# A change to a kernel

A Trainium2 kernel in Tile for eight cores. Each change is traced through the code before it is run; then its result is given, and at the end why.

## The inputs

From the reference program:

~~~python
D_MODEL = 1024
BATCH = 1
SEQ = 256
DEPTH = 2
HEAD_DIM = 64
A_HEADS = 4
MOBA_BLOCK = 256
MOBA_TOPK = 3
MOBA_Q_CHUNK = 128
B_HEADS = 8
B_KV_HEADS = 2
WINDOW = 128
C_HEADS = 4
SB_Q_BLOCK = 128
MEM_LEN = 256
X_HEADS = 4
X_HEAD_DIM = 128
D_FF = 2816
N_EXPERTS = 8
TOP_K = 2
D_FF_EXPERT = 3584
ROPE_THETA = 10000.0
EPS = 1e-6
N_BRANCH = 3
A_W = A_HEADS * HEAD_DIM
B_QW = B_HEADS * HEAD_DIM
B_KVW = B_KV_HEADS * HEAD_DIM
C_W = C_HEADS * HEAD_DIM
X_W = X_HEADS * X_HEAD_DIM
IN_W = 3 * A_W + B_QW + 2 * B_KVW + 3 * C_W + N_BRANCH * D_MODEL
N_DENSE = (DEPTH + 1) // 2
N_MOE = DEPTH // 2
kernel_name = "hybrid_moba_swa_stickbreak_gated_moe"
F32 = jnp.float32
_drawn_inputs = setup_float32
def setup_float32(seed: int = 0) -> dict:
    key = jax.random.key(0)
    ks = jax.random.split(key, 24)
    def w(k, shape, fan_in):
        return jax.random.normal(k, shape, F32) * (fan_in ** -0.5)
    def gain(k, shape):
        return 1.0 + 0.02 * jax.random.normal(k, shape, F32)
    return {
        "x": jax.random.normal(ks[0], (BATCH, SEQ, D_MODEL), F32),
        "mem": jax.random.normal(ks[1], (BATCH, MEM_LEN, D_MODEL), F32),
        "norm_mix": gain(ks[2], (DEPTH, D_MODEL)),
        "w_in": w(ks[3], (DEPTH, D_MODEL, IN_W), D_MODEL),
        "w_proj_a": w(ks[4], (DEPTH, A_W, D_MODEL), A_W),
        "w_proj_b": w(ks[5], (DEPTH, B_QW, D_MODEL), B_QW),
        "w_proj_c": w(ks[6], (DEPTH, C_W, D_MODEL), C_W),
        "w_mix_out": w(ks[7], (DEPTH, D_MODEL, D_MODEL), D_MODEL),
        "sinks": 0.5 * jax.random.normal(ks[8], (DEPTH, B_HEADS), F32),
        "norm_cross": gain(ks[9], (DEPTH, D_MODEL)),
        "norm_mem": gain(ks[10], (DEPTH, D_MODEL)),
        "w_xq": w(ks[11], (DEPTH, D_MODEL, X_W), D_MODEL),
        "w_xkv": w(ks[12], (DEPTH, D_MODEL, 2 * X_W), D_MODEL),
        "w_xo": w(ks[13], (DEPTH, X_W, D_MODEL), X_W),
        "norm_ffn": gain(ks[14], (DEPTH, D_MODEL)),
        "ffn_gate": w(ks[15], (N_DENSE, D_MODEL, D_FF), D_MODEL),
        "ffn_up": w(ks[16], (N_DENSE, D_MODEL, D_FF), D_MODEL),
        "ffn_down": w(ks[17], (N_DENSE, D_FF, D_MODEL), D_FF),
        "moe_router": w(ks[18], (N_MOE, D_MODEL, N_EXPERTS), D_MODEL),
        "moe_gate": w(ks[19], (N_MOE, N_EXPERTS, D_MODEL, D_FF_EXPERT), D_MODEL),
        "moe_up": w(ks[20], (N_MOE, N_EXPERTS, D_MODEL, D_FF_EXPERT), D_MODEL),
        "moe_down": w(ks[21], (N_MOE, N_EXPERTS, D_FF_EXPERT, D_MODEL), D_FF_EXPERT),
        "final_norm": gain(ks[22], (D_MODEL,)),
    }
def setup_float32(seed=0):
    import zlib
    import numpy as np
    out = dict(_drawn_inputs(seed))
    spreads = {}
    factors = {'sinks': 4.112,
     'norm_cross': 4.447,
     'norm_mem': 2.782,
     'final_norm': 7.996,
     'norm_ffn': 2.719}
    for name, (base, spread) in spreads.items():
        noise = np.random.default_rng([zlib.crc32(name.encode()), seed]).standard_normal(out[name].shape)
        drawn = base * np.exp(spread * noise) if base else spread * noise
        out[name] = jnp.asarray(drawn.astype(out[name].dtype))
    for name, factor in factors.items():
        out[name] = (out[name] * factor).astype(out[name].dtype)
    return out
def setup_inputs():
    return {k: jnp.asarray(v).astype(jnp.bfloat16) for k, v in setup_float32(0).items()}
~~~

## The kernel

This version passes the check below. Parts that the changes do not touch are left out, as marked.

~~~python
import numpy as np
import concourse.bass as bass
from concourse import mybir
BF = mybir.dt.bfloat16
F32 = mybir.dt.float32
F16 = mybir.dt.float16
ACT = mybir.ActivationFunctionType
OP = mybir.AluOpType
AX = mybir.AxisListType
GROUPS = [list(range(8))]
EPS = 1e-6
NEG = -1e30
# ... lines 13 to 23 left out
def make_consts():
# ... lines 25 to 28 left out
    half = 32
    inv = 10000.0 ** (-np.arange(half, dtype=np.float32) / half)
# ... lines 31 to 37 left out
    rope = np.concatenate([ctab * qs, stab * qs], axis=1)
# ... lines 39 to 50 left out
    return ident, perm, rope, masks, mb
def kernel(tc, ins, outs):
    nc = tc.nc
    import ml_dtypes
    ident, perm, rope, masks, mb = make_consts()
    d_ip = nc.inline_tensor(np.concatenate([ident, perm], axis=1).astype(np.float16), name="c_ip")
    d_rope = nc.inline_tensor(rope, name="c_rope")
# ... lines 58 to 62 left out
    d_mb = nc.inline_tensor(mb.astype(ml_dtypes.bfloat16), name="c_mb")
    V, S, G, PE, SP = nc.vector, nc.scalar, nc.gpsimd, nc.tensor, nc.sync
    sp_pid = nc.sync.partition_id()
    sp_half = nc.sync.snap(sp_pid % 2)
    sp_h2 = nc.sync.snap(sp_pid // 2)
    sp_h4 = nc.sync.snap(sp_pid // 4)
    pe_half = nc.tensor.snap(nc.tensor.partition_id() % 2)
# ... lines 70 to 75 stand in the diff
        wp = es.enter_context(tc.sbuf_pool(name="wp", bufs=1))
        ap = es.enter_context(tc.sbuf_pool(name="ap", bufs=1))
        pp = es.enter_context(tc.psum_pool(name="pp", bufs=1))
        banks = list(range(8))
        turn = [0]
        def ps(name="ps", bank=None):
            if bank is None:
                bank = banks[turn[0] % len(banks)]
                turn[0] += 1
            return pp.tile([128, 512], F32, name=name, tag="b%d" % bank)
# ... lines 86 to 95 left out
        x_tok = ap.tile([32, 1024], BF, name="x_tok", tag="mm")
# ... lines 97 to 99 left out
        I16, PERM = ip[:, 0:128], ip[:, 128:256]
        A = nc.scalar
        grow = cp.tile([72, 128], BF, name="grow")
        for i, nm in enumerate(("norm_mix", "norm_cross", "norm_mem", "norm_ffn")):
            A.dma_start(out=grow[16 * i:16 * i + 16, :], in_=ins[nm].rearrange("l (k p) -> (l k) p", p=128))
        A.dma_start(out=grow[64:72, :], in_=ins["final_norm"].rearrange("(k p) -> k p", p=128))
        W = {}
        def alloc_layer(l):
            W["qkv", l] = wt_([128, 8, 9, 64], "wqkv%d" % l, 0)
            W["gate", l] = wt_([128, 8, 384], "wgate%d" % l, 9216)
            W["proj", l] = wt_([128, 8, 1024], "wproj%d" % l, 16384)
# ... lines 111 to 114 left out
        def q_qkv(l, order):
# ... lines 116 to 119 left out
            for j in order:
                job(lambda j=j: wdma(W["qkv", l][:, :, j, :], w[:, :, bass.ds(offs[j], 64)]))
        def q_gate(l):
            w = ins["w_in"][l].rearrange("(k p) n -> p k n", p=128)
            for h in range(4):
                job(lambda h=h: wdma(W["gate", l][:, 2 * h:2 * h + 2], w[:, 2 * h:2 * h + 2, bass.ds(2304 + sp_pid * 384, 384)]))
        def q_rows(key, l, src, k0, kn, step):
            v = src.rearrange("(k p) n -> p k n", p=128)
            for k in range(0, kn, step):
                job(lambda k=k: wdma(W[key, l][:, k0 + k:k0 + k + step], v[:, k:k + step, :]))
# ... lines 130 to 139 left out
        def q_xkv(l):
            src = ins["w_xkv"][l].rearrange("(k p) n -> p k n", p=128)
            for i in range(2):
                job(lambda i=i: wdma(W["xkv", l][:, :, i, :], src[:, :, bass.ds(512 * i + sp_h2 * 128, 128)]))
        alloc_layer(0)
        rp = cp.tile([128, 2, 256], F32, name="rp")
        mk = cp.tile([128, 512], BF, name="mk")
        mbt = [cp.tile([128, 386], BF, name="mb%d" % l) for l in range(2)]
        mem_tok = ap.tile([128, 2, 1024], BF, name="mem_tok", tag="rec")
        q_qkv(0, (2, 3, 0, 1, 4, 5, 6, 7, 8))
        A.dma_start(out=rp[:], in_=d_rope[:].rearrange("p (a n) -> p a n", a=2))
# ... lines 151 to 164 left out
        for i, nm in enumerate(("ffn_gate", "ffn_up")):
# ... lines 166 to 176 left out
        def q_moe(i):
            c, w = i // 3, i % 3
            cs = slice(c * 512, (c + 1) * 512)
            if w == 2:
                src = ins["moe_down"][0, 0, cs, :].rearrange("(k p) n -> p k n", p=128)
                for h in range(4):
                    job(lambda h=h: wdma(mw[i][:, h:h + 1], src[:, h:h + 1]))
            else:
                src = ins[("moe_gate", "moe_up")[w]][0, 0, :, cs].rearrange("(k p) n -> p k n", p=128)
# ... lines 186 to 193 left out
        islot = cp.tile([128, 2], F32, name="islot")
        G.iota(islot[:], pattern=[[128, 2]], base=0, channel_multiplier=1, allow_small_or_imprecise_dtypes=True)
        ones = cp.tile([128, 128], BF, name="ones")
        V.memset(ones[:], 1.0)
        ones32 = cp.tile([128, 128], F32, name="ones32")
        V.memset(ones32[:], 1.0)
# ... lines 200 to 203 left out
        obuf = cp.tile([128, 8, 2, 32], F16, name="obuf")
        G.memset(obuf[:], 0.0)
        cbuf = cp.tile([128, 8, 32], F16, name="cbuf")
        G.memset(cbuf[:], 0.0)
        pgn = ps("pgn")
        PE.matmul(pgn[:, 0:72], grow[:], I16[0:72, 0:72], start=True, stop=True)
        gn = cp.tile([128, 9, 8], F32, name="gn")
        V.tensor_copy(gn[:].rearrange("p a b -> p (a b)"), pgn[:, 0:72])
        gains = {nm: gn[:, 2 * i:2 * i + 2, :] for i, nm in enumerate(("norm_mix", "norm_cross", "norm_mem", "norm_ffn"))}
# ... lines 213 to 218 left out
        def exchange2(d1, s1, p1, d2, s2, p2):
            with tc.collective(replica_groups=GROUPS, shared_outs=[d1, d2], sems=2) as cc:
                r1, r2 = cc.sems
                i1 = cc.remote_dma_broadcast_einops(d1, s1, remote_sem=r1, **p1)
                i2 = cc.remote_dma_broadcast_einops(d2, s2, remote_sem=r2, **p2)
                cc.wait_inc(r1, i1, acquire=[d1])
                cc.wait_inc(r2, i2, acquire=[d2])
        GATHER = dict(repeat="R p f -> S p R f")
        A2A = dict(rearrange="R p S f -> S p R f")
        def allgather(dst, src):
            exchange(dst, src, repeat="R p f -> S p R f")
        def alltoall(dst, src):
            exchange(dst, src, rearrange="R p S f -> S p R f")
        def square(xt, tag):
            sq = ap.tile([128, 8, 32], BF, name="sq" + tag, tag="sq")
            S.activation(sq[:], xt, ACT.Square)
            return sq
        def rstd_from(sq, tag, mul=1.0):
            p = ps()
            for k in range(8):
                PE.matmul(p[0:32, 0:1], sq[:, k, :], ones[:, 0:1], start=(k == 0), stop=(k == 7))
            v = ap.tile([32, 1], F32, name="v" + tag, tag="v")
# ... lines 241 to 256 stand in the diff
            for m in range(2):
                i = V.tensor_copy(hp[:, :, m * 128:(m + 1) * 128].rearrange("p k (r t) -> p k r t", t=32),
                              h4[:, 4 * m:4 * m + 4].rearrange("p r k t -> p k r t"))
            return hp, i
        def transpose_in(tok, tag):
            p = ps()
            for k in range(8):
                PE.matmul(p[:, k * 32:(k + 1) * 32], tok[:, k * 128:(k + 1) * 128], I16[0:32, 0:32], start=True, stop=True)
            t = cp.tile([128, 8, 32], F32, name="xT" + tag, tag="xres", bufs=2)
            V.tensor_copy(t[:].rearrange("p k t -> p (k t)"), p[:, 0:256])
# ... lines 267 to 272 stand in the diff
        hall = ap.tile([128, 8, 8, 32], F16, name="hall", tag="hall")
        allgather(hall[:].rearrange("p r k t -> p r (k t)"), flat(h))
        mem = {}
        kv = {}
        def mem_prep():
            mT = cp.tile([128, 8, 256], BF, name="mT")
            for k2 in range(4):
                p = ps("pmT")
                for i in range(2):
                    for m in range(2):
                        PE.matmul(p[:, i * 256 + m * 128:i * 256 + (m + 1) * 128], mem_tok[:, m, (k2 * 2 + i) * 128:(k2 * 2 + i + 1) * 128], I16, start=True, stop=True)
                S.copy(mT[:, k2 * 2:k2 * 2 + 2, :].rearrange("p a b -> p (a b)"), p[:, 0:512])
            msq = ap.tile([128, 8, 256], BF, name="msq", tag="send")
            S.activation(msq[:], mT[:], ACT.Square)
            pms = ps("pms")
            for m in range(2):
                for k in range(8):
                    PE.matmul(pms[:, m:m + 1], msq[:, k, m * 128:(m + 1) * 128], ones[:, 0:1], start=(k == 0), stop=(k == 7))
            rv = ap.tile([128, 2], F32, name="rvm", tag="rvm")
            V.tensor_scalar(rv[:], pms[:, 0:2], 1.0 / 1024, EPS, OP.mult, OP.add)
            rmem = cp.tile([128, 258], F32, name="rmem")
            G.tensor_tensor(rmem[:, 256:258], rv[:], pw[:, 0:2], OP.pow)
            rdg = ap.tile([128, 2, 128], F32, name="rdg", tag="th")
            pmr = ps("pmr")
            for m in range(2):
                V.tensor_scalar(rdg[:, m, :], I16, rmem[:, 256 + m:257 + m], None, OP.mult)
                PE.matmul(pmr[:, m * 128:(m + 1) * 128], ones32[:], rdg[:, m, :], start=True, stop=True)
            V.tensor_copy(rmem[:, 0:256], pmr[:, 0:256])
            mem["T"], mem["r"] = mT, rmem
        def mem_split(l):
            mT = mem["T"]
            mhi = ap.tile([128, 8, 256], BF, name="mhi%d" % l, tag="mhi")
            mlo = ap.tile([128, 8, 256], BF, name="mlo%d" % l, tag="mlo")
            for k in range(8):
                g = gains["norm_mem"][:, l, k:k + 1]
                S.activation(mhi[:, k], mT[:, k], ACT.Copy, scale=g)
                V.scalar_tensor_tensor(mlo[:, k], mT[:, k], g, mhi[:, k], OP.mult, OP.subtract)
            mem["hi"], mem["lo"] = mhi, mlo
        def mem_mm(l):
            wkv = W["xkv", l]
            rmem = mem["r"]
            mhi, mlo = mem["hi"], mem["lo"]
            p = ps()
            for i, z in enumerate((mhi, mlo)):
# ... lines 317 to 319 left out
            V.tensor_tensor(kx[:], p[:, 0:256], rmem[:, 0:256], OP.mult)
            vx = cp.tile([128, 2, 128], F16, name="vx%d" % l)
            p2 = ps()
            for m in range(2):
                for i, z in enumerate((mhi, mlo)):
                    for k in range(8):
                        PE.matmul(p2[:, m * 128:(m + 1) * 128], z[:, k, m * 128:(m + 1) * 128], wkv[:, k, 1, :], start=(i == 0 and k == 0), stop=(i == 1 and k == 7))
                S.activation(vx[:, m, :], p2[:, m * 128:(m + 1) * 128], ACT.Copy, scale=rmem[:, 256 + m:257 + m])
            return kx, vx
        def split_gain(xt, g, tag):
            xg = ap.tile([128, 8, 32], F32, name="xs" + tag, tag="xg")
            V.tensor_tensor(xg[:], xt[:], g.unsqueeze(2).to_broadcast([128, 8, 32]), OP.mult)
            hi = ap.tile([128, 8, 32], BF, name="xhi" + tag, tag="xhi")
            S.copy(hi[:], xg[:])
            lo = ap.tile([128, 8, 32], BF, name="xlo" + tag, tag="xlo")
            V.tensor_tensor(lo[:], xg[:], hi[:], OP.subtract)
            return xg, hi, lo
        dm = cp.tile([128, 1], F32, name="dm")
        def dummy(f, src):
            S.activation(dm[0:src.shape[0]], src, f)
        def softmax_T(p, lo, hi, keytiles, tag, bank, scale=1.0):
            n = hi - lo
            nm = ap.tile([128, 1], F32, name="nm" + tag, tag="nm" + tag)
            V.tensor_reduce(nm[:], p[:, lo:hi], AX.X, OP.max, negate=True)
            e = ap.tile([128, n], F16, name="e" + tag, tag="e" + tag)
            sm = ap.tile([128, 1], F32, name="sm" + tag, tag="sm" + tag)
            S.activation(e[:], p[:, lo:hi], ACT.Exp, bias=nm[:], scale=1.0, accum_out=sm[:])
            rv = ap.tile([128, 1], F32, name="rv" + tag, tag="rv" + tag)
            V.reciprocal(rv[:], sm[:])
            dg = ap.tile([128, 128], F16, name="dg" + tag, tag="dg" + tag)
            V.tensor_scalar(dg[:], I16, rv[:], None, OP.mult)
            for i in range(keytiles):
                PE.matmul(bank[:, i * 128:(i + 1) * 128], e[:, i * 128:(i + 1) * 128], dg[:], start=True, stop=True)
        def mixer(l, hall, xt):
            wqkv, wgate = W["qkv", l], W["gate", l]
            def hT(k):
                return hall[:, :, k, :]
            def qk(j, name):
                p = ps(name)
# ... lines 359 to 455 stand in the diff
            for kt in range(2):
                i = V.tensor_tensor(ac[0:64, kt], o4[0:64, kt, 0], o4[0:64, kt, 1], OP.add)
                V.tensor_tensor(ac[64:128, kt], o4[0:64, kt, 2], o4[0:64, kt, 3], OP.add)
            o2 = orec[:].rearrange("p (kt r) j t -> p kt r j t", r=2)
            S.copy(bt[0:64], o2[64:128, :, 0, 0, :])
# ... lines 461 to 483 stand in the diff
                for k in range(8):
                    PE.matmul(pm[:, j * 32:(j + 1) * 32], wmix[:, k, j * 128:(j + 1) * 128], m16[:, k, :], start=(k == 0), stop=(k == 7))
            xn = cp.tile([128, 8, 32], F32, name="xm%d" % l, tag="xres", bufs=2)
            V.tensor_tensor(flat(xn), flat(xt), pm[:, 0:256], OP.add)
            return xn
        def cross(l, xt):
# ... lines 490 to 503 stand in the diff
            qr = ap.tile([128, 8, 32], F32, name="qr", tag="qr")
            alltoall(qr[:], qs[:].rearrange("p h r t -> p (h r) t"))
            if l == 0:
                kv[0] = mem_mm(0)
            kx, vx = kv[l]
            qx = ap.tile([128, 128], F32, name="qx", tag="qx")
            i = V.tensor_copy(qx[:].rearrange("p (r t) -> p r t", t=32), qr[:, bass.ds(v_half * 4, 4), :])
            hook("qr", l, i)
            L = ps("Lx")
            PE.matmul(L[:, 0:256], qx[:], kx[:], start=True, stop=True)
            t = ps("tx")
            softmax_T(L, 0, 256, 2, "x", t[:, 0:256])
# ... lines 516 to 519 left out
            po = ps("pox")
            for i in range(2):
                PE.matmul(po[:, 0:128], vx[:, i, :], pxT[:, i, :], start=(i == 0), stop=(i == 1))
            V.tensor_copy(cbuf[:, bass.ds(v_half * 4, 4), :], po[:, 0:128].rearrange("p (s t) -> p s t", t=32))
# ... lines 524 to 527 left out
            i = V.tensor_tensor(co[:], c2[:, :, 0, :], c2[:, :, 1, :], OP.add)
            hook("crec", l, i)
            wo = W["wo", l]
            pm = ps("pwo")
            for j in range(8):
                for k in range(4):
                    PE.matmul(pm[:, j * 32:(j + 1) * 32], wo[:, k, j * 128:(j + 1) * 128], co[:, k, :], start=(k == 0), stop=(k == 3))
            xn = cp.tile([128, 8, 32], F32, name="xc%d" % l, tag="xres", bufs=2)
            V.tensor_tensor(flat(xn), flat(xt), pm[:, 0:256], OP.add)
            return xn
        def reduce_add(send, xt, name):
# ... lines 539 to 544 stand in the diff
                PE.matmul(p[:, 0:256], I16, rec[:, r, :], start=(r == 0), stop=(r == 7))
            xn = cp.tile([128, 8, 32], F32, name=name, tag="xres", bufs=2)
            i = V.tensor_tensor(flat(xn), flat(xt), p[:, 0:256], OP.add)
            hook("rec", name, i)
            return xn
        def ffn(xt):
            hf = ap.tile([128, 8, 32], F16, name="hf", tag="h")
            norm(xt[:], gains["norm_ffn"][:, 0, :], hf[:], "f0")
            fa = ap.tile([128, 8, 8, 32], F16, name="fa", tag="hall")
            allgather(fa[:].rearrange("p r k t -> p r (k t)"), flat(hf))
            hid = ap.tile([128, 3, 256], F16, name="hid", tag="mm")
            for f in range(3):
                n = 128 if f < 2 else 96
                p = ps("pf")
                for u in range(2):
                    for k in range(8):
                        i = PE.matmul(p[0:n, u * 256:(u + 1) * 256], wfg[:, k, u, f * 128:f * 128 + n], fa[:, :, k, :], start=(k == 0), stop=(k == 7))
                        if f == u == k == 0:
                            hook("fa", 0, i)
                sl = ap.tile([128, 256], F32, name="sl", tag="tg", bufs=2)
# ... lines 565 to 571 stand in the diff
                for i in range(2):
                    j = jj * 2 + i
                    for f in range(3):
                        n = 128 if f < 2 else 96
                        PE.matmul(p[:, i * 256:(i + 1) * 256], wfd[0:n, f, j * 128:(j + 1) * 128], hid[0:n, f, :], start=(f == 0), stop=(f == 2))
                dst = send[:, :, jj * 2:jj * 2 + 2, :].rearrange("p s j t -> p j s t")
                src = p[:, 0:512].rearrange("p (j s t) -> p j s t", j=2, t=32)
                if jj % 2 == 0:
                    V.tensor_copy(dst, src)
                else:
                    S.copy(dst, src)
            return reduce_add(send, xt, "xf0")
        def moe(xt):
            pf = [ps("pf%d" % i, bank=i) for i in range(3)]
            for t in pf:
                V.memset(t[:], 0.0)
# ... lines 588 to 601 stand in the diff
            V.max(mx[:], lg[:])
            df = ap.tile([32, 1], F32, name="df", tag="df")
            V.tensor_scalar(df[:], mx[:, 0:1], mx[:, 1:2], rt2[:], OP.subtract, OP.mult)
            th = ap.tile([32, 1], F32, name="th2", tag="th2")
            S.activation(th[:], df[:], ACT.Tanh, scale=0.5)
            is1 = ap.tile([32, 8], F32, name="is1", tag="is1")
            V.tensor_scalar(is1[:], lg[:], mx[:, 0:1], -0.5, OP.is_ge, OP.add)
            V.tensor_scalar(is1[:], is1[:], th[:], 0.5, OP.mult, OP.add)
            wt = ap.tile([32, 8], F32, name="wt", tag="wt")
            V.scalar_tensor_tensor(wt[:], lg[:], mx[:, 1:2], is1[:], OP.is_ge, OP.mult)
            wrec = ap.tile([32, 8], F32, name="wrec", tag="wrec")
            dummy(ACT.Silu, th[:])
            exchange2(fa[:].rearrange("p r k t -> p r (k t)"), flat(hf), GATHER, wrec[:].unsqueeze(2), wt[:].unsqueeze(2), A2A)
            hp, i = repack(fa, "f1")
            hook("fam", 1, i)
            htok = ap.tile([128, 2, 1024], BF, name="htok", tag="mhi")
            for m in range(2):
                for q in range(2):
                    p = ps("ptk")
                    for k in range(4):
                        PE.matmul(p[:, k * 128:(k + 1) * 128], hp[:, 4 * q + k, m * 128:(m + 1) * 128], I16, start=True, stop=True)
                    dst = htok[:, m, q * 512:(q + 1) * 512]
                    if q:
                        S.copy(dst, p[:])
                    else:
                        V.tensor_copy(dst, p[:])
            acc = [ps("acc%d" % i, bank=4 + i) for i in range(4)]
            banks[:] = [3]
            sel = ap.tile([32, 8], F32, name="sel", tag="sel")
            V.tensor_scalar(sel[:], wrec[:], 0.0, None, OP.is_gt)
            cum = ap.tile([32, 8], F32, name="cum", tag="cum")
            V.tensor_tensor_scan(cum[:], sel[:], sel[:], 0.0, OP.add, OP.bypass)
            tot = ap.tile([32, 1], F16, name="tot", tag="tot")
            V.tensor_copy(tot[:], cum[:, 7:8])
            pc = ps("pc")
# ... lines 637 to 641 left out
            V.scalar_tensor_tensor(off[:], sel[:], -999.0, cum[:], OP.mult, OP.add)
            pos = ap.tile([32, 8], F16, name="pos", tag="pos")
            V.tensor_scalar(pos[:], off[:], pc[0:32, 0:1], 998.0, OP.add, OP.add)
            for r in range(4):
                PE.matmul(pc[:, 8:10], shift[:, 96 - 32 * r:224 - 32 * r], pos[:, r:r + 5:4], start=(r == 0), stop=(r == 3))
# ... lines 647 to 652 left out
            for m in range(2):
                V.tensor_scalar(P[:, m, :], iota[:], psl[:, m:m + 1], None, OP.is_equal)
            X = ap.tile([128, 8, 256], BF, name="X", tag="mlo")
            for q in range(4):
# ... lines 657 to 660 left out
                dst = X[:, 2 * q:2 * q + 2, :].rearrange("p a b -> p (a b)")
                if q % 2:
                    S.copy(dst, acc[q][:])
# ... lines 664 to 667 left out
            def spread(v, name):
                d = ap.tile([32, 8, 32], F16, name="d" + name, tag="dgw")
                V.tensor_tensor(d[:], I16[0:32, 0:32].unsqueeze(1).to_broadcast([32, 8, 32]), v[:].unsqueeze(2).to_broadcast([32, 8, 32]), OP.mult)
                p = ps("p" + name)
                PE.matmul(p[:, 0:256], ones16[0:32, :], d[:], start=True, stop=True)
                t = ap.tile([128, 256], F32, name=name, tag={"wb": "qs", "pb": "qr"}[name])
# ... lines 674 to 683 stand in the diff
                    hids[c] = ap.tile([128, 4, 256], BF, name="hidm", tag="hidm", bufs=2)
                p = pf[(4 * c + f) % 3]
                for ui in range(2):
                    for k in range(8):
                        PE.matmul(sh(p[:, ui * 256:(ui + 1) * 256]), mw[3 * c + ui][:, k, f * 128:(f + 1) * 128], sh(X[:, k, :]), start=(k == 0), stop=(k == 7))
                sl = ap.tile([128, 256], F32, name="sl", tag="tg", bufs=2)
                S.activation(sl[:], p[:, 0:256], ACT.Silu)
                V.tensor_tensor(hids[c][:, f, :], sl[:], p[:, 256:512], OP.mult)
            def down(c, f):
                for j in range(8):
                    PE.matmul(sh(acc[j // 2][:, (j % 2) * 256:(j % 2) * 256 + 256]), mw[3 * c + 2][:, f, j * 128:(j + 1) * 128], sh(hids[c][:, f, :]),
                              start=(c == 0 and f == 0 and j % 2 == 0), stop=(c == 6 and f == 3), skip_group_check=True)
            for F in range(30):
                if F < 28:
                    up(F // 4, F % 4)
                    if F % 4 == 3:
                        for i in (F // 4 * 3, F // 4 * 3 + 1):
# ... lines 701 to 706 stand in the diff
                        moe_alloc(F // 4 * 3 - 1 + 15)
                        q_moe(F // 4 * 3 - 1 + 15)
            y = ap.tile([128, 8, 256], F16, name="y", tag="hp")
            for q in range(4):
                dst = y[:, 2 * q:2 * q + 2, :].rearrange("p a b -> p (a b)")
                if q % 2:
                    S.copy(dst, acc[q][:])
                else:
                    V.tensor_copy(dst, acc[q][:])
            banks[:] = list(range(8))
            yt = ap.tile([128, 2, 1024], F16, name="yt", tag="mhi")
            for q in range(2):
                for m in range(2):
                    p = ps("pyt")
                    for k in range(4):
                        PE.matmul(p[:, k * 128:(k + 1) * 128], y[:, 4 * q + k, m * 128:(m + 1) * 128], I16, start=True, stop=True)
                    dst = yt[:, m, q * 512:(q + 1) * 512]
                    if m:
                        S.copy(dst, p[:])
# ... lines 726 to 728 left out
            for jj in range(4):
                p = ps("psc")
                for i in range(2):
                    j = 2 * jj + i
                    for m in range(2):
                        PE.matmul(p[:, i * 256:(i + 1) * 256], yt[:, m, j * 128:(j + 1) * 128], PT[:, m, :], start=(m == 0), stop=(m == 1))
                dst = send[:, :, jj * 2:jj * 2 + 2, :].rearrange("p s j t -> p j s t")
                src = p[:].rearrange("p (j s t) -> p j s t", j=2, t=32)
                if jj % 2:
                    S.copy(dst, src)
# ... lines 739 to 745 left out
        def hook(name, l, inst):
            pass
        moes(0, 1)
        xt = mixer(0, hall, x0)
# ... lines 750 to 763 left out
        hall1 = ap.tile([128, 8, 8, 32], F16, name="hall1", tag="hall")
        allgather(hall1[:].rearrange("p r k t -> p r (k t)"), flat(h1))
# ... lines 766 to 772 left out
        p = ps("pout")
        for k in range(8):
            j, i = k // 2, k % 2
            PE.matmul(p[32 * j:32 * j + 32, i * 128:(i + 1) * 128], yf[:, k, :], I16, start=True, stop=True, tile_position=(0, 32 * j))
# ... lines 777 to 782 left out
~~~

## The check

Each version is built for the chip and then run in the instruction-level simulator with its race detector on. The run must end, and the outputs must be finite and agree with the reference within bounds. A version can fail by a data race, a semaphore race, a deadlock, NaN or inf, wrong values, a read of memory that it has not written, or a refusal by the build. The simulator fills memory that was never written with NaN and refuses most reads of bytes that still belong to an earlier tile. Tile gives a tile its slot at its first write; tiles of one tag take their slots in the order in which the code first writes them, while other ready work may be reordered; a deadlock over slots is found when the kernel is built. The race detector takes semaphore waits and drains, with what follows from them, as order. Queue order serves between TensorE's matmuls and transposes, except in the row-tile case below; on another engine it does not order a compute instruction's write after an earlier compute instruction's read, whatever the distance. It also counts as data races, when nothing orders them, two engines on one PSUM bank and 32-partition quadrant, reads included; two matmuls from different row tiles of one tiling mode into one bank and quadrant; and two Pool instructions in which different Q7 cores both read or both write the same 16 partitions, the cores being counted from each operand's start partition. A wait on an engine's compute instruction covers its earlier compute instructions. Most reads of SBUF or PSUM bytes last written under another tensor's name are refused, padding included.

## Change 1, to the kernel above

~~~diff
--- before.py
+++ after.py
@@ -70,6 +70,7 @@
     v_pid = nc.vector.partition_id()
     v_half = nc.vector.snap(v_pid % 2)
     a_pid = nc.scalar.partition_id()
+    a_half = nc.scalar.snap(a_pid % 2)
     from contextlib import ExitStack
     with ExitStack() as es:
         cp = es.enter_context(tc.sbuf_pool(name="cp", bufs=1))
@@ -241,16 +242,18 @@
             V.tensor_scalar(v[:], p[0:32, 0:1], mul / 1024, mul * EPS, OP.mult, OP.add)
             r = ap.tile([32, 1], F32, name="r" + tag, tag="r")
             G.tensor_tensor(r[:], v[:], pw[0:32, 0:1], OP.pow)
-            dg = ap.tile([32, 32], F32, name="rd" + tag, tag="rd")
-            V.tensor_scalar(dg[:], I16[0:32, 0:32], r[:], None, OP.mult)
-            p2 = ps()
-            PE.matmul(p2[:, 0:32], ones32[0:32, :], dg[:], start=True, stop=True)
-            return r, p2[:, 0:32]
+            def finish():
+                dg = ap.tile([32, 32], F32, name="rd" + tag, tag="rd")
+                V.tensor_scalar(dg[:], I16[0:32, 0:32], r[:], None, OP.mult)
+                p2 = ps()
+                PE.matmul(p2[:, 0:32], ones32[0:32, :], dg[:], start=True, stop=True)
+                return p2[:, 0:32]
+            return r, finish
         def norm(xt, g, out, tag):
             sq = square(xt, tag)
             xg = ap.tile([128, 8, 32], F32, name="xg" + tag, tag="xg")
             V.tensor_tensor(xg[:], xt, g.unsqueeze(2).to_broadcast([128, 8, 32]), OP.mult)
-            _, r = rstd_from(sq, tag)
+            r = rstd_from(sq, tag)[1]()
             V.tensor_tensor(out, xg[:], r.unsqueeze(1).to_broadcast([128, 8, 32]), OP.mult)
         def repack(h4, tag):
             hp = ap.tile([128, 8, 256], F16, name="hp" + tag, tag="hp")
@@ -267,6 +270,7 @@
             return t
         def flat(t):
             return t[:].rearrange("p a b -> p (a b)")
+        es.enter_context(tc.manual_schedule(engines={mybir.EngineType.PE, mybir.EngineType.Activation, mybir.EngineType.DVE}))
         x0 = transpose_in(x_tok, "x")
         h = ap.tile([128, 8, 32], F16, name="h", tag="h")
         norm(x0[:], gains["norm_mix"][:, 0, :], h[:], "m0")
@@ -359,97 +363,137 @@
                 for k in range(8):
                     PE.matmul(p[:, 0:256], wqkv[:, k, j:j + 2, :], hT(k), start=(k == 0), stop=(k == 7))
                 return p
-            def rope_of(p, tag, qdst, kdst, half):
-                cs = ap.tile([128, 2, 256], F16, name="cs" + tag, tag="cs" + tag)
-                V.tensor_tensor(cs[:, 0, :], p[:, 0:256], rp[:, 0, :], OP.mult)
-                V.tensor_tensor(cs[:, 1, :], p[:, 0:256], rp[:, 1, :], OP.mult)
-                p2 = ps("rope" + tag)
-                PE.matmul(p2[:, 0:256], I16, cs[:, 0, :], start=True, stop=False)
-                PE.matmul(p2[:, 0:256], PERM, cs[:, 1, :], start=False, stop=True)
-                S.copy(kdst, p2[64:128, 0:256])
-                if half:
-                    V.tensor_copy(qdst, p2[0:64, bass.ds(v_half * 128, 128)])
-                else:
-                    V.tensor_copy(qdst, p2[0:64, 0:256])
             qA = ap.tile([64, 128], F16, name="qA", tag="qA")
             kA = ap.tile([64, 256], F16, name="kA", tag="kA")
             qB = ap.tile([64, 256], F16, name="qB", tag="qB")
             kB = ap.tile([64, 256], F16, name="kB", tag="kB")
             qC = ap.tile([64, 128], F16, name="qC", tag="qC")
             kC = ap.tile([64, 256], F16, name="kC", tag="kC")
-            pB = qk(2, "pB")
-            rope_of(pB, "B", qB[:], kB[:], False)
-            pA = qk(0, "pA")
-            rope_of(pA, "A", qA[:], kA[:], True)
-            pC = qk(4, "pC")
-            V.tensor_scalar(qC[:], pC[0:64, bass.ds(v_half * 128, 128)], 0.125, None, OP.mult)
-            S.copy(kC[:], pC[64:128, 0:256])
-            hp, ri = repack(hall, "m%d" % l)
-            hook("hall", l, ri)
-            pv = ps("pv")
-            for m in range(2):
-                for k in range(8):
-                    PE.matmul(pv[:, m * 192:(m + 1) * 192], hp[:, k, m * 128:(m + 1) * 128], wqkv[:, k, 6:9, :], start=(k == 0), stop=(k == 7))
             vv = ap.tile([128, 2, 192], F16, name="vv", tag="vv")
-            S.copy(vv[:].rearrange("p a b -> p (a b)"), pv[:, 0:384])
-            LB = ps("LB")
-            PE.matmul(LB[:, 0:386], I16, mbt[l][:], start=True, stop=False)
-            PE.matmul(LB[:, 0:128], qB[:, 0:128], kB[:, 0:128], start=False, stop=False)
-            PE.matmul(LB[:, 129:385], qB[:, 128:256], kB[:, 0:256], start=False, stop=True)
-            LA = ps("LA")
-            PE.matmul(LA[:, 0:256], I16, mk[:, 0:256], start=True, stop=False)
-            PE.matmul(LA[:, 0:256], qA[:], kA[:], start=False, stop=True)
-            LC = ps("LC")
-            PE.matmul(LC[:, 0:256], I16, mk[:, 256:512], start=True, stop=False)
-            PE.matmul(LC[:, 0:256], qC[:], kC[:], start=False, stop=True)
             gsend = ap.tile([128, 8, 3, 32], F16, name="gsend", tag="gsend")
-            def gate(j):
+            pT = ap.tile([128, 7, 128], F16, name="pT", tag="pT")
+            sc = ap.tile([128, 257], F32, name="sc", tag="sc")
+            tgs = {}
+            def gate_mm(j):
                 p = ps("pg")
                 for k in range(8):
                     PE.matmul(p[:, 0:256], wgate[:, k, j * 128:(j + 1) * 128], hT(k), start=(k == 0), stop=(k == 7))
-                tg = ap.tile([128, 256], F32, name="tg", tag="tg", bufs=2)
-                S.activation(tg[:], p[:, 0:256], ACT.Tanh, scale=0.5)
-                V.tensor_scalar(gsend[:, :, j, :], tg[:].rearrange("p (s t) -> p s t", t=32), 0.5, 0.5, OP.mult, OP.add)
-            pT = ap.tile([128, 7, 128], F16, name="pT", tag="pT")
-            t1 = ps("t1")
-            softmax_T(LB, 0, 129, 1, "b0", t1[:, 0:128])
-            softmax_T(LB, 129, 386, 2, "b1", t1[:, 128:384])
-            V.tensor_copy(pT[:, 0:3, :].rearrange("p a b -> p (a b)"), t1[:, 0:384])
-            gate(0)
-            t2 = ps("t2")
-            softmax_T(LA, 0, 256, 2, "a", t2[:, 0:256])
-            gate(1)
+                tgs[j] = p
+            def gate_act(j):
+                p = tgs[j]
+                tgs[j] = ap.tile([128, 256], F32, name="tg", tag="tg", bufs=2)
+                S.activation(tgs[j][:], p[:, 0:256], ACT.Tanh, scale=0.5)
+            def gate_out(j):
+                V.tensor_scalar(gsend[:, :, j, :], tgs[j][:].rearrange("p (s t) -> p s t", t=32), 0.5, 0.5, OP.mult, OP.add)
+            def rope_cs(p, tag):
+                cs = ap.tile([128, 2, 256], F16, name="cs" + tag, tag="cs" + tag)
+                V.tensor_tensor(cs[:, 0, :], p[:, 0:256], rp[:, 0, :], OP.mult)
+                V.tensor_tensor(cs[:, 1, :], p[:, 0:256], rp[:, 1, :], OP.mult)
+                return cs
+            def rope_mm(cs, tag):
+                p2 = ps("rope" + tag)
+                PE.matmul(p2[:, 0:256], I16, cs[:, 0, :], start=True, stop=False)
+                PE.matmul(p2[:, 0:256], PERM, cs[:, 1, :], start=False, stop=True)
+                return p2
+            LB, LA, LC = ps("LB", 5), ps("LA", 6), ps("LC", 7)
+            banks[:] = [0, 1, 2, 3, 4]
+            turn[0] = 0
+            PE.matmul(LB[:, 0:386], I16, mbt[l][:], start=True, stop=False)
+            PE.matmul(LA[:, 0:256], I16, mk[:, 0:256], start=True, stop=False)
+            PE.matmul(LC[:, 0:256], I16, mk[:, 256:512], start=True, stop=False)
+            V.memset(sc[:, 256:257], 1.0)
+            hp, _ = repack(hall, "m%d" % l)
+            pB = qk(2, "pB")
+            csB = rope_cs(pB, "B")
+            pC = qk(4, "pC")
+            S.copy(kC[:], pC[64:128, 0:256])
+            S.mul(qC[:], pC[0:64, bass.ds(a_half * 128, 128)], 0.125)
+            pA = qk(0, "pA")
+            csA = rope_cs(pA, "A")
+            PE.matmul(LC[:, 0:256], qC[:], kC[:], start=False, stop=True)
             th = ap.tile([128, 256], F32, name="th", tag="th")
             S.activation(th[:], LC[:, 0:256], ACT.Tanh, scale=0.5)
+            rB = rope_mm(csB, "B")
+            S.copy(kB[:], rB[64:128, 0:256])
+            S.copy(qB[:], rB[0:64, 0:256])
+            pv = ps("pv")
+            def v_mm(m):
+                for k in range(8):
+                    PE.matmul(pv[:, m * 192:(m + 1) * 192], hp[:, k, m * 128:(m + 1) * 128], wqkv[:, k, 6:9, :], start=(k == 0), stop=(k == 7))
+            v_mm(0)
             kp = ap.tile([128, 256], F32, name="kp", tag="kp")
             V.tensor_scalar(kp[:], th[:], -0.5, 0.5, OP.mult, OP.add)
-            sc = ap.tile([128, 257], F32, name="sc", tag="sc")
-            V.memset(sc[:, 256:257], 1.0)
+            rA = rope_mm(csA, "A")
+            S.copy(kA[:], rA[64:128, 0:256])
+            V.tensor_copy(qA[:], rA[0:64, bass.ds(v_half * 128, 128)])
+            PE.matmul(LB[:, 0:128], qB[:, 0:128], kB[:, 0:128], start=False, stop=False)
+            PE.matmul(LB[:, 129:385], qB[:, 128:256], kB[:, 0:256], start=False, stop=True)
+            parts = {"b0": (LB, 0, 129), "b1": (LB, 129, 386), "a": (LA, 0, 256)}
+            nm, e, sm, dg = {}, {}, {}, {}
+            def sm_max(t):
+                L, lo, hi = parts[t]
+                nm[t] = ap.tile([128, 1], F32, name="nm" + t, tag="nm" + t)
+                V.tensor_reduce(nm[t][:], L[:, lo:hi], AX.X, OP.max, negate=True)
+            def sm_exp(t):
+                L, lo, hi = parts[t]
+                e[t] = ap.tile([128, hi - lo], F16, name="e" + t, tag="e" + t)
+                sm[t] = ap.tile([128, 1], F32, name="sm" + t, tag="sm" + t)
+                S.activation(e[t][:], L[:, lo:hi], ACT.Exp, bias=nm[t][:], scale=1.0, accum_out=sm[t][:])
+            def sm_diag(t):
+                rv = ap.tile([128, 1], F32, name="rv" + t, tag="rv" + t)
+                V.reciprocal(rv[:], sm[t][:])
+                dg[t] = ap.tile([128, 128], F16, name="dg" + t, tag="dg" + t)
+                V.tensor_scalar(dg[t][:], I16, rv[:], None, OP.mult)
+            sm_max("b0")
+            sm_max("b1")
+            v_mm(1)
+            PE.matmul(LA[:, 0:256], qA[:], kA[:], start=False, stop=True)
+            sm_max("a")
+            sm_exp("b0")
+            sm_exp("b1")
             V.tensor_tensor_scan(sc[:, 255::-1], kp[:, ::-1], kp[:, ::-1], 1.0, OP.mult, OP.bypass)
+            sm_exp("a")
+            gate_mm(0)
+            S.copy(vv[:].rearrange("p a b -> p (a b)"), pv[:, 0:384])
+            gate_act(0)
+            sm_diag("b0")
+            sm_diag("b1")
             wC = ap.tile([128, 256], F16, name="wC", tag="wC")
             V.tensor_tensor(wC[:], sc[:, 1:257], sc[:, 0:256], OP.subtract)
+            sm_diag("a")
+            t1, t2 = ps("t1"), ps("t2")
+            PE.matmul(t1[:, 0:128], e["b0"][:, 0:128], dg["b0"][:], start=True, stop=True)
+            for i in range(2):
+                PE.matmul(t1[:, 128 + i * 128:256 + i * 128], e["b1"][:, i * 128:(i + 1) * 128], dg["b1"][:], start=True, stop=True)
             for i in range(2):
                 PE.matmul(t2[:, 256 + i * 128:384 + i * 128], wC[:, i * 128:(i + 1) * 128], I16, start=True, stop=True)
+            for i in range(2):
+                PE.matmul(t2[:, i * 128:(i + 1) * 128], e["a"][:, i * 128:(i + 1) * 128], dg["a"][:], start=True, stop=True)
+            V.tensor_copy(pT[:, 0:3, :].rearrange("p a b -> p (a b)"), t1[:, 0:384])
             S.copy(pT[:, 3:7, :].rearrange("p a b -> p (a b)"), t2[:, 0:512])
-            gate(2)
-            po = ps("po")
-            PE.matmul(po[64:128, 0:128], vv[:, 0, 64:128], pT[:, 0, :], start=True, stop=True)
+            gate_out(0)
+            gate_mm(1)
+            po, po2 = ps("po"), ps("po2")
+            PE.matmul(po2[64:128, 0:128], vv[:, 0, 64:128], pT[:, 0, :], start=True, stop=True)
             for i in range(2):
-                PE.matmul(po[64:128, 128:256], vv[:, i, 64:128], pT[:, 1 + i, :], start=(i == 0), stop=(i == 1))
+                PE.matmul(po2[64:128, 128:256], vv[:, i, 64:128], pT[:, 1 + i, :], start=(i == 0), stop=(i == 1))
             for i in range(2):
                 PE.matmul(po[0:64, 0:128], vv[:, i, 0:64], pT[:, 3 + i, :], start=(i == 0), stop=(i == 1))
             for i in range(2):
                 PE.matmul(po[0:64, 128:256], vv[:, i, 128:192], pT[:, 5 + i, :], start=(i == 0), stop=(i == 1))
-            S.copy(obuf[64:128, :, 0, :], po[64:128, 0:256].rearrange("p (s t) -> p s t", t=32))
-            for j in range(2):
-                V.tensor_copy(obuf[0:64, bass.ds(v_half * 4, 4), j, :], po[0:64, j * 128:(j + 1) * 128].rearrange("p (s t) -> p s t", t=32))
+            S.copy(obuf[64:128, :, 0, :], po2[64:128, 0:256].rearrange("p (s t) -> p s t", t=32))
+            V.tensor_copy(obuf[0:64, bass.ds(v_half * 4, 4), :, :].rearrange("p s j t -> p j s t"), po[0:64, 0:256].rearrange("p (j s t) -> p j s t", j=2, t=32))
+            gate_act(1)
+            gate_out(1)
+            gate_mm(2)
+            gate_act(2)
+            gate_out(2)
             orec = ap.tile([128, 8, 2, 32], F16, name="orec", tag="orec")
+            banks[:] = [5, 6, 7, 0, 1, 2, 3, 4]
+            turn[0] = 0
             grec = ap.tile([128, 24, 32], F16, name="grec", tag="grec")
             exchange2(orec[:].rearrange("p r j t -> p r (j t)"), obuf[:].rearrange("p r j t -> p r (j t)"), A2A,
                       grec[:].rearrange("p (r j) t -> p r (j t)", r=8), gsend[:].rearrange("p s j t -> p s (j t)"), A2A)
-            if l == 0:
-                mem_prep()
-                mem_split(0)
             ac = ap.tile([128, 2, 2, 32], F16, name="ac", tag="ac")
             bt = ap.tile([128, 4, 32], F16, name="bt", tag="bt")
             o4 = orec[:].rearrange("p (kt r) j t -> p kt r j t", r=4)
@@ -461,23 +505,21 @@
             S.copy(bt[64:128], o2[64:128, :, 1, 0, :])
             hook("orec", l, i)
             wproj = W["proj", l]
-            yab = ps("yab")
-            yc = ps("yc")
-            for j in range(8):
-                cs_ = slice(j * 128, (j + 1) * 128)
-                for k in range(4):
-                    PE.matmul(yab[:, 256 + j * 32:288 + j * 32], wproj[:, 2 + k, cs_], bt[:, k, :], start=(k == 0), stop=(k == 3))
-                for k in range(2):
-                    PE.matmul(yab[:, j * 32:(j + 1) * 32], wproj[:, k, cs_], ac[:, k, 0, :], start=(k == 0), stop=(k == 1))
-                for k in range(2):
-                    PE.matmul(yc[:, j * 32:(j + 1) * 32], wproj[:, 6 + k, cs_], ac[:, k, 1, :], start=(k == 0), stop=(k == 1))
-            mm = ap.tile([128, 3, 256], F32, name="mm", tag="mm")
+            ys = [ps("y%d" % i) for i in range(3)]
             gf = grec[:].rearrange("p a t -> p (a t)")
-            V.tensor_tensor(mm[:, 0:2, :].rearrange("p a b -> p (a b)"), yab[:, 0:512], gf[:, 0:512], OP.mult)
-            V.tensor_tensor(mm[:, 2, :], yc[:, 0:256], gf[:, 512:768], OP.mult)
-            V.tensor_tensor(mm[:, 0, :], mm[:, 0, :], mm[:, 1, :], OP.add)
+            mm = [ap.tile([128, 256], F16, name="mm%d" % i, tag="mm%d" % i) for i in range(4)]
             m16 = ap.tile([128, 8, 32], F16, name="m16", tag="m16")
-            V.tensor_tensor(flat(m16), mm[:, 0, :], mm[:, 2, :], OP.add)
+            for br, rhs, k0, kn in ((0, lambda k: ac[:, k, 0, :], 0, 2), (2, lambda k: ac[:, k, 1, :], 6, 2), (1, lambda k: bt[:, k, :], 2, 4)):
+                for j in range(8):
+                    for k in range(kn):
+                        PE.matmul(ys[br][:, j * 32:(j + 1) * 32], wproj[:, k0 + k, j * 128:(j + 1) * 128], rhs(k), start=(k == 0), stop=(k == kn - 1))
+                V.tensor_tensor(mm[br][:], ys[br][:, 0:256], gf[:, br * 256:(br + 1) * 256], OP.mult)
+                if br == 2:
+                    V.tensor_tensor(mm[3][:], mm[0][:], mm[2][:], OP.add)
+            V.tensor_tensor(flat(m16), mm[1][:], mm[3][:], OP.add)
+            if l == 0:
+                mem_prep()
+                mem_split(0)
             wmix = W["mix", l]
             pm = ps("pm")
             for j in range(8):
@@ -490,14 +532,16 @@
             wq = W["xq", l]
             sq = square(xt[:], "c%d" % l)
             _, hi, lo = split_gain(xt, gains["norm_cross"][:, l, :], "c%d" % l)
-            _, r = rstd_from(sq, "c%d" % l, 128.0)
+            rt_c, finish = rstd_from(sq, "c%d" % l, 128.0)
+            p = ps("pq")
+            for i, z in enumerate((hi, lo)):
+                for j in range(4):
+                    for k in range(8):
+                        PE.matmul(p[:, j * 32:(j + 1) * 32], wq[:, k, j * 128:(j + 1) * 128], z[:, k, :], start=(i == j == k == 0), stop=(i == 1 and k == 7), skip_group_check=True)
+                if i == 0:
+                    r = finish()
             rb = ap.tile([128, 32], F32, name="rb", tag="rb")
             V.tensor_copy(rb[:], r)
-            p = ps("pq")
-            for j in range(4):
-                for i, z in enumerate((hi, lo)):
-                    for k in range(8):
-                        PE.matmul(p[:, j * 32:(j + 1) * 32], wq[:, k, j * 128:(j + 1) * 128], z[:, k, :], start=(i == 0 and k == 0), stop=(i == 1 and k == 7))
             qs = ap.tile([128, 4, 2, 32], F32, name="qs", tag="qs")
             V.tensor_tensor(qs[:], p[:, 0:128].rearrange("p (h t) -> p h t", h=4).unsqueeze(2).to_broadcast([128, 4, 2, 32]),
                             rb[:].unsqueeze(1).unsqueeze(1).to_broadcast([128, 4, 2, 32]), OP.mult)
@@ -539,6 +583,7 @@
             rec = ap.tile([128, 8, 256], F16, name="rec", tag="rec")
             alltoall(rec[:], send[:].rearrange("p s j t -> p s (j t)"))
             if name == "xf0":
+                mem_split(1)
                 kv[1] = mem_mm(1)
             p = ps("pr")
             for r in range(8):
@@ -565,7 +610,6 @@
                 S.activation(sl[0:n], p[0:n, 0:256], ACT.Silu)
                 V.tensor_tensor(hid[0:n, f, :], sl[0:n], p[0:n, 256:512], OP.mult)
             dummy(ACT.Exp, hid[0:96, 2, 0:1])
-            mem_split(1)
             send = ap.tile([128, 8, 8, 32], F16, name="send", tag="send")
             for jj in range(4):
                 p = ps("pd")
@@ -588,14 +632,15 @@
             banks[:] = [3, 4, 5, 6, 7]
             sq = square(xt[:], "f1")
             xg, hi, lo = split_gain(xt, gains["norm_ffn"][:, 1, :], "f1")
-            rt2, r = rstd_from(sq, "f1")
-            hf = ap.tile([128, 8, 32], F16, name="hfm", tag="h")
-            V.tensor_tensor(hf[:], xg[:], r.unsqueeze(1).to_broadcast([128, 8, 32]), OP.mult)
-            fa = ap.tile([128, 8, 8, 32], F16, name="fam", tag="hall")
+            rt2, finish = rstd_from(sq, "f1")
             pr = ps("prt")
             for i, z in enumerate((hi, lo)):
                 for k in range(8):
                     PE.matmul(pr[0:32, 0:8], z[:, k, :], wr[:, k, :], start=(i == 0 and k == 0), stop=(i == 1 and k == 7))
+            r = finish()
+            hf = ap.tile([128, 8, 32], F16, name="hfm", tag="h")
+            V.tensor_tensor(hf[:], xg[:], r.unsqueeze(1).to_broadcast([128, 8, 32]), OP.mult)
+            fa = ap.tile([128, 8, 8, 32], F16, name="fam", tag="hall")
             lg = ap.tile([32, 8], F32, name="lg", tag="lg")
             V.tensor_copy(lg[:], pr[0:32, 0:8])
             mx = ap.tile([32, 8], F32, name="mx", tag="mx")
@@ -674,10 +719,6 @@
                 S.copy(t[:], p[:, 0:256])
                 return t
             PT = ap.tile([128, 2, 256], F16, name="PT", tag="pT")
-            wb = spread(wrec, "wb")
-            pb = spread(pos, "pb")
-            for q in range(2):
-                V.scalar_tensor_tensor(PT[:, q, :], pb[:], islot[:, q:q + 1], wb[:], OP.is_equal, OP.mult)
             hids = {}
             def up(c, f):
                 if f == 0:
@@ -701,6 +742,11 @@
                             if i + 15 < 21:
                                 moe_alloc(i + 15)
                                 q_moe(i + 15)
+                if F == 1:
+                    wb = spread(wrec, "wb")
+                    pb = spread(pos, "pb")
+                    for q in range(2):
+                        V.scalar_tensor_tensor(PT[:, q, :], pb[:], islot[:, q:q + 1], wb[:], OP.is_equal, OP.mult)
                 if F >= 2:
                     down((F - 2) // 4, (F - 2) % 4)
                     if F % 4 == 1 and F // 4 * 3 - 1 + 15 < 21:
~~~

### Trace

1. Hunks, in order.
- `a_half` is snapped on the scalar engine.
- `rstd_from` returns `(r, finish)`; tag "rd" and one PSUM tile move into `finish`, and `norm` calls it at once.
- `manual_schedule` fixes PE, Activation and DVE to code order.
- The mixer is reordered: banks 5, 6, 7 for LB, LA, LC, a five-bank rotation for the rest, qC on ScalarE, `po` split in two, and one obuf copy for two.
- After the exchange: three `ys` tiles, tags mm0 to mm3 in F16, `mem_prep` and `mem_split(0)` later.
- `cross`: one `start` for the whole pq bank, `finish()` between halves.
- `mem_split(1)` moves from `ffn` to `reduce_add`.
- `moe`: router matmuls before `finish()`; `spread` and PT move into the loop at F == 1.

2. Does every caller match the new return? `norm` takes `[1]()`; `cross` unpacks `rt_c, finish`; `moe` unpacks `rt2, finish`, and `rt2[:]` still reaches the df instruction. `r` is written by the Pool `pow` before `finish` is called. Lines 766 to 772 are left out; no printed line shows another caller.

3. Bank rotation in the mixer, with `turn[0] = 0` over [0,1,2,3,4]: pB 0, pC 1, pA 2, ropeB 3, pv 4, ropeA 0, pg0 1, t1 2, t2 3, pg1 4, po 0, po2 1, pg2 2. Could a fixed order deadlock on a slot? ropeA needs pB's readers, the two csB products, written earlier. pg0 needs kC and qC, earlier on S. t1 needs csA. t2 needs kB and qB. pg1 needs the vv copy, placed after gate_mm(0) and before gate_mm(1). po needs kA and qA; po2 needs gate_act(0); pg2 needs the pT copy from t1. Each releasing reader stands before the new writer in the code, and none needs that writer.

4. Cross-engine order. PE: masks, pB, pC, pA, LC product, ropeB, v_mm(0), ropeA, LB products, v_mm(1), LA product. V: memset, repack, csB, csA, kp, qA, maxima. S: kC, qC, th, kB, qB, kA, exponentials. The LC product needs only S's first two copies, which need pC. `kp` waits for `th`, but csA is already before it, so ropeA is not held by V. `sm_max("a")` waits for the LA product, which needs qA and kA, both earlier. `sm_exp("b0")` comes after both maxima of LB. Every edge points backward in code order, hence no cycle.

5. Open accumulation groups. LB's mask writes 0:386 with start; the products at 0:128 and 129:385 add where bits are set. Could another start clear those bits meanwhile? The Trainium skill's PSUM page limits a `first_mm` clear to its own 2 KiB bank, and the rotation excludes 5, 6, 7 until the list is reset after the gates. The LA and LC groups are alone likewise. In pv, v_mm(0) finishes its eight matmuls before v_mm(1) starts columns 192:384. In t2, all four matmuls are single, so a later start loses no data.

6. PSUM collisions. LB is read by V (two maxima), then by S (two exponentials); Tile orders two engines on one bank within a tensor. rA is read by S at 64:128 and by V at 0:64, different quadrants. `po2` is only S's and `po` only V's.

7. Operands. `S.mul(qC[:], pC[0:64, bass.ds(a_half * 128, 128)], 0.125)`: the register belongs to the same engine; a 4-byte PSUM read at column 0 or 128; output 64 x 128 F16 in SBUF. The obuf copy: destination [64, 2, 4, 32], source 256 columns as (2, 4, 32); j=0 takes columns 0:128, as the removed loop did. Partitions 64:128 stay S's.

8. Indices of softmax and t1: b0 is 129 wide and uses 0:128; b1 is 257 wide and uses 0:256, landing in t1 at 128 and 256. pT slots 0, 1, 2 come from t1, 3 and 4 from "a", 5 and 6 from wC. The po matmuls use 3 + i with vv 0:64, 5 + i with 128:192, and B with 64:128. `sc[:, 256]` is written by the early memset, 0 to 255 by the scan, before wC reads both. Nothing is unwritten.

9. gates: `tg` has two buffers. The third gate_act needs tgs[0] released; gate_out(0) is earlier on V. All three j slices of gsend are written before the exchange.

10. Projection. Reset list [5,6,7,0,1,2,3,4]: y0 5, y1 6, y2 7, whose earlier tenants were read by the exponentials and `th`. Branch 0 uses wproj 0 and 1, branch 2 uses 6 and 7, branch 1 uses 2 to 5, each times gf at br*256, matching the removed columns. At br == 2, mm[0] and mm[2] exist; mm[1] is added last. Rounding to F16 precedes a sum that was already F16, a difference near 5e-4 relative.

11. Layer 0 continues: pmT 0, 1, 2, 3; pms 4; pmr 5; pm 6. pmr waits for mm[0]'s read of y0, and pm for mm[1]'s read of y1, both emitted. rdg takes tag "th" after kp. mem_prep still precedes `mem_mm(0)` in cross.

12. pq in cross: `start=(i == j == k == 0)` is true once. That matmul clears the bank and writes columns 0:32. For j = 1, i = 0, k = 0 the bits at 32:64 are clear, so it overwrites; k = 1 adds. At i = 1 all columns add. The skill's PSUM page gives this idiom for disjoint columns. Could `finish()` disturb it? Its tile is bank 1 when pq is bank 0 (layer 0), and consecutive turns always differ.

13. mem_split(1) now runs after the `rec` exchange and immediately before `mem_mm(1)`. mhi and mlo were last read by `mem_mm(0)`, so the slots are free; mem["T"] is in the constant pool. htok and X take those tags later, after kv[1].

14. moe: pr's sixteen matmuls need hi and lo, not r; then `finish()` takes another bank of five. In the loop F = 0 and F = 1 run up(0,0), up(0,1), then spread in bank 3, whose pc was read before. The second `d` on tag "dgw" waits for the first PE matmul, whose only inputs are already issued. wrec and pos are not overwritten. Tags qs and qr are from cross, finished. F = 2 begins down(0,0), in banks 4 to 7; the last trip, F = 29, touches no spread tile. PT is complete long before the psc matmuls.

15. Space: four tags of 512 B add 2048; tag "mm" drops from 3072 to x_tok's 2048. Net growth is 1024 B per partition; the total cannot be formed from printed lines.

16. Weighing: the new fixed order has no backward dependence found, and the bits and indices hold. The riskiest new access is the pq accumulation with one start, closed by `start=(i == j == k == 0)` on disjoint columns. What remains is the 1 KiB of space and left-out lines under the fixed order. The forecast is a pass.

Verdict before the run: it passes the check (chance of passing: 83 in 100).

### Result

The version passed the check.

## Why change 1 passed

A near version deadlocked:

~~~text
concourse.bass_interp.DeadlockException: Deadlock detected!
Tile ropeA_345 (needed by I-346, InstMatmult from kernel.py::395) is waiting for a slot of tag 'b4' of pool 'pp' (bufs=1); all of that tag's slots are held by LB_281.
Tile wqkv1_683 (needed by I-690, InstDMACopy from kernel.py::91) is waiting for a slot of tag 'wqkv1' (without tag= or offset=, a tile's tag is its name) of pool 'wp' (bufs=1); live tiles on the bytes of that tag's free slots: wqkv0_124.
If the tiles on a line above must be live at the same time, raise bufs= for their tag or give some of them another tag.
[cut]
~~~

From that version to this one:

~~~diff
--- before.py
+++ after.py
@@ -396,5 +396,7 @@
                 PE.matmul(p2[:, 0:256], PERM, cs[:, 1, :], start=False, stop=True)
                 return p2
-            LB, LA, LC = ps("LB"), ps("LA"), ps("LC")
+            LB, LA, LC = ps("LB", 5), ps("LA", 6), ps("LC", 7)
+            banks[:] = [0, 1, 2, 3, 4]
+            turn[0] = 0
             PE.matmul(LB[:, 0:386], I16, mbt[l][:], start=True, stop=False)
             PE.matmul(LA[:, 0:256], I16, mk[:, 0:256], start=True, stop=False)
@@ -488,4 +490,6 @@
             gate_out(2)
             orec = ap.tile([128, 8, 2, 32], F16, name="orec", tag="orec")
+            banks[:] = [5, 6, 7, 0, 1, 2, 3, 4]
+            turn[0] = 0
             grec = ap.tile([128, 24, 32], F16, name="grec", tag="grec")
             exchange2(orec[:].rearrange("p r j t -> p r (j t)"), obuf[:].rearrange("p r j t -> p r (j t)"), A2A,
~~~

The easiest place to break was a PSUM slot wait inside the fixed PE order. LB, LA and LC are written early by the mask matmuls but stay live until their products are done and read. Every later `ps()` tile must avoid their banks until then.

`LB, LA, LC = ps("LB", 5), ps("LA", 6), ps("LC", 7)` with `banks[:] = [0, 1, 2, 3, 4]` ensures this. ropeA then lands on bank 0, whose tenant pB was already read by the `rope_cs` products.

In the near version the three tiles came from the ordinary eight-bank rotation. The message puts LB on `b4`. Counting on gives LA 5, LC 6, pB 7, pC 0, pA 1, ropeB 2, pv 3, ropeA 4, exactly the tile it names as waiting. LB could be released only after its qB and kB products and their readers. Those products follow `rope_mm(csA, "A")` on PE, and `manual_schedule` keeps that order, so ropeA waited for work behind itself. The wqkv1 line is likely a consequence: wqkv0 still had `v_mm(1)` to serve, also behind ropeA.

The deciding rule comes from the code and the message: `bufs=1` gives one slot per bank tag, and a fixed engine order cannot step past a blocked instruction.

The trace in hindsight. Steps 3 and 4 decided it: the bank rotation was run by hand, and each bank's releasing reader was found to stand before its next writer; step 5 named the exclusion of banks 5, 6 and 7. Recounted, the mixer rotation, banks 5, 6, 7 for the `ys` tiles, pq on 0 and `finish()` on 1 in layer 0, and the net 1024 B all agree with the code. Steps 2, 14 and 15 rested partly on left-out lines: other callers of `rstd_from`, the readers of pc, and the space total. The pass settles for this checker the space doubt, the fixed order through unseen lines, and the F16 rounding in mm; it settles nothing about the chip.

To carry over. When engine order is fixed and a PSUM tile is written early but finished late, run the bank rotation by hand and check that no tile whose matmul precedes the late finish on the same engine is given that bank.
